# A change to a kernel

A Trainium2 kernel in raw Bass. Each change is traced through the code before it is run; then its result is given, and at the end why.

## The inputs

From the reference program:

~~~python
D_MODEL = 1024
BATCH = 1
SEQ = 256
DEPTH = 2
CHUNK = 64
HEAD_DIM = 64
ROPE_THETA = 10000.0
NORM_EPS = 1e-6
A_GROUPS = 4
A_WIDTH = A_GROUPS * HEAD_DIM
A_BLOCK = 128
B_Q_HEADS = 8
B_KV_HEADS = 2
B_WINDOW = 128
B_WIN_CHUNKS = B_WINDOW // CHUNK
C_HEADS = 4
C_LATENT = 128
C_IDX_HEADS = 4
C_IDX_DIM = 64
C_TOPK_MAX = 256
C_Q_BLOCK = 128
D_GROUPS = 4
D_GROUP_DIM = 64
D_WIDTH = D_GROUPS * D_GROUP_DIM
D_POOL_SIZES = (2, 4, 8, 16)
N_BRANCH = 4
FFN_HIDDEN = ((-(-8 * D_MODEL // 3) + 255) // 256) * 256
IN_SIZES = (
    2 * A_WIDTH,
    B_Q_HEADS * HEAD_DIM,
    B_KV_HEADS * HEAD_DIM,
    B_KV_HEADS * HEAD_DIM,
    C_HEADS * HEAD_DIM,
    C_LATENT,
    C_IDX_HEADS * C_IDX_DIM,
    C_IDX_DIM,
    C_IDX_HEADS,
    D_WIDTH,
    N_BRANCH * D_MODEL,
)
IN_WIDTH = int(sum(IN_SIZES))
kernel_name = 'hybrid_gated_streaming_block'
~~~

The reference program's inputs, by name, type and shape:

~~~text
x: float32 [1, 256, 1024]
positions: int32 [1, 256]
norm_mix: float32 [2, 1024]
w_in: float32 [2, 1024, 6340]
a_v_gain: float32 [2, 256]
a_w_spatial: float32 [2, 4, 128, 128]
a_b_spatial: float32 [2, 4, 128]
a_w_out: float32 [2, 256, 1024]
b_q_gain: float32 [2, 64]
b_k_gain: float32 [2, 64]
b_sinks: float32 [2, 8]
b_w_out: float32 [2, 512, 1024]
c_q_gain: float32 [2, 64]
c_k_gain: float32 [2, 64]
c_latent_gain: float32 [2, 128]
c_w_uk: float32 [2, 128, 64]
c_w_uv: float32 [2, 128, 64]
c_w_out: float32 [2, 256, 1024]
d_w_group: float32 [2, 4, 64, 64]
d_scale: float32 [2, 256]
d_w_out: float32 [2, 256, 1024]
w_o: float32 [2, 1024, 1024]
norm_ffn: float32 [2, 1024]
w_gate_up: float32 [2, 1024, 5632]
w_down: float32 [2, 2816, 1024]
~~~

## The kernel

This version passes the check below. Parts that the changes do not touch are left out, as marked.

~~~python
from contextlib import ExitStack
import numpy as np
import concourse.bass as bass
from concourse import mybir
F32 = mybir.dt.float32
F32R = mybir.dt.float32r
I32 = mybir.dt.int32
ALU = mybir.AluOpType
ACT = mybir.ActivationFunctionType
AX_X = mybir.AxisListType.X
P = 128
D_MODEL = 1024
SEQ = 256
# ... lines 14 to 22 left out
FFN = 2816
TB = SEQ // P
# ... lines 25 to 28 left out
N = 512
PIECES = 4
FC = 256
NF = FFN // FC
# ... lines 33 to 38 left out
PROJ = [("idx", C_LAT, C_ZD - C_LAT), ("kv", C_BK, N), ("bq", C_BQ, N), ("za", C_ZA, N), ("zd", C_ZD, 256)]
BRANCHES = ["A", "D", "B", "C"]
BRANCH_ID = {"A": 0, "B": 1, "C": 2, "D": 3}
OUT_K = {"A": 2, "B": 4, "C": 2, "D": 2}
PAIRS = -(-NF // 2)
def pair_of(j):
# ... lines 45 to 51 stand in the diff
        first[key] = len(units)
        units.extend(parts)
    for j, (name, _, _) in enumerate(PROJ):
        add(("proj", name), [("in", PROJ[j][1], PROJ[j][2], h) for h in range(2)])
    for b in BRANCHES:
        for c in range(2):
            col = C_ZG + BRANCH_ID[b] * D_MODEL + c * N
            add(("gate", b, c), [("in", col, N, h) for h in range(2)])
# ... lines 60 to 74 left out
UNITS, FIRST = plan_units()
NU = len(UNITS)
RING = 5
assert NU % RING == 0
SLOT = []
for kind, _, _, k in UNITS:
# ... lines 81 to 85 left out
ATTN = [("B", 0), ("B", 1), ("C", 0), ("C", 1)]
def turned_blocks(i):
    return 2 if ATTN[i][0] == "B" else ATTN[i][1] + 1
def main_uses():
    uses, pair = [], 0
    def chunk(name):
        nonlocal pair
        for tb in range(TB):
            uses.append(((*name, tb), 2 * pair + tb))
        pair = 1 - pair
    for name, _, _ in PROJ:
# ... lines 97 to 113 left out
def mixer_uses():
    def turned(stage):
        return [((stage, tb, h), (2 + h) if tb == 0 else h) for tb in range(TB) for h in range(2)]
    uses = turned("hT")
    uses += [(("latT",), 1), (("TI", 0), 2), (("TI", 1), 3), (("kv",), 0),
# ... lines 119 to 122 left out
    for i, (m, tb) in enumerate(ATTN):
        if i + 1 < len(ATTN):
            for k in range(2):
                uses.append((("S", i + 1, k), k))
        for k in range(turned_blocks(i)):
            uses.append((("T", i, k), 2 + k))
        uses.append((("Y", i), 3 if m == "B" else (0, 2)[tb]))
# ... lines 130 to 136 stand in the diff
    for name, bank in uses:
        at[name] = (bank, per[bank])
        per[bank] += 1
    return at, per
MAIN, MAIN_PER = numbered(main_uses())
MIX, MIX_PER = numbered(mixer_uses())
# ... lines 143 to 159 left out
QUARTER = 32
QUARTERS = P // QUARTER
MOVES = QUARTERS * QUARTERS
class Signal:
    def __init__(self, sem, per_layer, early=0):
        self.sem, self.per_layer, self.early = sem, per_layer, early
    def nth(self, l, n):
        return self.sem, l * self.per_layer + (n + self.early)
def trunk_kernel(nc, x, positions, norm_mix, w_in, a_v_gain, a_w_spatial, a_b_spatial, a_w_out,
# ... lines 169 to 172 left out
    with ExitStack() as ctx:
# ... lines 174 to 184 left out
        y_ac_hi = sb("y_ac_hi", [P, 2, SEQ], F32R)
        y_ac_lo = sb("y_ac_lo", [P, 2, SEQ], F32R)
        y_d_hi = sb("y_d_hi", [P, 2, SEQ], F32R)
        y_d_lo = sb("y_d_lo", [P, 2, SEQ], F32R)
        y_h_hi = sb("y_h_hi", [P, 4, SEQ], F32R)
        y_h_lo = sb("y_h_lo", [P, 4, SEQ], F32R)
        merged = sb("merged", [P, TB, D_MODEL])
# ... lines 192 to 207 left out
        logits = sb("logits", [P, 4, SEQ])
        probs = sb("probs", [P, 4, SEQ])
# ... lines 210 to 226 left out
        ident = sb("ident", [P, P])
# ... lines 228 to 247 left out
        mix = ctx.enter_context(nc.psum_tensor("mix", [P, 4, N], F32))
        early = []
        def signal(name, per_layer):
            return Signal(sem(name), per_layer)
# ... lines 252 to 268 left out
        place_free = signal("place_free", NU)
        main_full = [signal(f"main_full{b}", MAIN_PER[b]) for b in range(4)]
        main_drained = [signal_from_1(f"main_drained{b}", MAIN_PER[b]) for b in range(4)]
        mix_full = [signal(f"mix_full{b}", MIX_PER[b]) for b in range(4)]
        mix_drained = [signal_from_1(f"mix_drained{b}", MIX_PER[b]) for b in range(4)]
# ... lines 274 to 279 left out
        lat_normed = signal("lat_normed", 1)
        wt_masked = signal("wt_masked", 1)
        roped = {n: signal(f"roped_{n}", 1) for n in "IKQCJ"}
        za_squared = signal("za_squared", 2)
        gelu_arg = signal("gelu_arg", 2)
        gelu_tanh = signal("gelu_tanh", 2)
        gelu_ready = signal("gelu_ready", 2)
        v_normed = signal("v_normed", 1)
        ya_ready = signal("ya_ready", 1)
        y_hi = signal("y_hi", 2 + len(ATTN))
        indexed = signal("indexed", 2)
        merge_product = signal("merge_product", 16)
        row_max = signal("row_max", len(ATTN))
        exp_ready = signal("exp_ready", TB)
# ... lines 294 to 304 stand in the diff
        centred = sem("centred")
        averages = sem("averages")
        const_sin = sem("const_sin")
        gained_tables = {n: signal(f"gained_tables_{n}", 3) for n in "QKJ"}
        stored = sem("stored")
        alone_dve, alone_pe, alone_sp, alone_act = (sem(f"alone_{e}") for e in ("dve", "pe", "sp", "act"))
        def main_bank(*use):
            return MAIN[use][0]
        def mix_bank(*use):
            return MIX[use][0]
# ... lines 315 to 326 left out
        def mix_is_drained(l, *use):
            bank, n = MIX[use]
            return mix_drained[bank].nth(l, n + 1)
        def mix_is_free(l, *use):
            bank, n = MIX[use]
            return mix_drained[bank].nth(l, n)
# ... lines 333 to 368 left out
        def tok(tb):
            return slice(tb * P, (tb + 1) * P)
# ... lines 371 to 388 left out
                for tb in range(TB):
                    OUT_SLOT[b, c, tb] = AT["out", b] if OUT_K[b] == 2 else AT["out", b, c]
        WO = AT["wo", 0]
# ... lines 392 to 415 stand in the diff
        HEADS = {"I": (heads_a, roped_a), "K": (heads_b, roped_b), "Q": (heads_a, roped_a),
                 "C": (heads_c, roped_c)}
        gain_rows = lat_t[0:KT, 0:P]
        angle = logits[:, 0, 0:HD].rearrange("p (t k) -> p t k", t=TB)
        turns, reduced, whole = (logits[:, r, 0:2 * HD].rearrange("p (a t k) -> p a t k", a=2, t=TB) for r in (1, 2, 3))
        block = ctx.enter_context(nc.Block())
        @block.sync
        def _(sp):
            def load_positions():
                sp.dma_start(pos_i[:], positions[0].rearrange("(t p) -> p t", p=P),
                             allow_slow_non_contiguous=True).then_inc(pos_in, 16)
            def load_tokens(tb, h):
                cols = slice(h * N, (h + 1) * N)
                sp.dma_start(xs[:, tb, cols], x[0, tok(tb), cols]).then_inc(x_in[tb][h], 16)
            def load_unit(l, u):
                kind, a, b, h = UNITS[u]
                s = u % RING
                sp.wait_ge(*place_free.nth(l, u + 1)).then_inc(alone_sp, 1)
                rows = slice(h * PIECES * P, (h + 1) * PIECES * P)
# ... lines 435 to 460 left out
                elif kind == "gu":
                    for half in range(2):
                        c0 = half * FFN + a * FC
# ... lines 464 to 470 left out
            def load_gain(l):
                if l == 0:
                    sp.dma_start(gain_rows, norm_mix[0].rearrange("(k p) -> k p", p=P)).then_inc(gain_in.sem, 16)
                    return
                sp.wait_ge(*act_lo_ready.nth(l - 1, 4))
                sp.dma_start(g_mix[:], norm_mix[l].rearrange("(k p) -> p k", p=P),
                             allow_slow_non_contiguous=True).then_inc(gain_in.sem, 16)
            def load_params(l):
# ... lines 479 to 488 left out
                for dst, src in params:
                    sp.dma_start(dst, src, allow_slow_non_contiguous=True).then_inc(params_in.sem, 16)
            def load_late_params(l):
# ... lines 492 to 502 left out
                assert len(params) == N_LATE_PARAMS
                for dst, src in params:
                    sp.dma_start(dst, src, allow_slow_non_contiguous=True).then_inc(late_params_in.sem, 16)
            def load_middle(l):
                sp.wait_ge(*main_is_drained(l, "proj", "kv", 1))
                sp.dma_start(v_mid[0:CHUNK], v_b[CHUNK:P, 0]).then_inc(mid_in.sem, 16)
                sp.dma_start(v_mid[CHUNK:P], v_b[0:CHUNK, 1]).then_inc(mid_in.sem, 16)
            def move_pair(l, j, quarters):
                if quarters[0] == 0:
                    for f in pair_of(j):
                        for tb in range(TB):
                            sp.wait_ge(*mix_is_drained(l, "gu", f, tb))
                    if j > 0:
# ... lines 516 to 523 stand in the diff
            for l in range(DEPTH):
                load_unit(l, 0)
                load_unit(l, 1)
                if l > 0:
                    load_params(l)
                    load_late_params(l)
                for u in range(2, NU):
                    load_unit(l, u)
                    if (l, u) == (0, RING):
                        load_params(0)
                    if (l, u) == (0, RING + 2):
                        load_late_params(0)
                    if u == FIRST["gate", "A", 1] and l + 1 < DEPTH:
# ... lines 537 to 543 stand in the diff
            for tb in range(TB):
                for c in range(2):
                    sp.wait_ge(*main_drained[main_bank("dn", c, tb)].nth(DEPTH, 0))
                    cols = slice(c * N, (c + 1) * N)
                    sp.dma_start(out[0, tok(tb), cols], xs[:, tb, cols]).then_inc(stored, 16)
            sp.wait_ge(stored, 2 * TB * 16)
        @block.gpsimd
        def _(pool):
# ... lines 552 to 557 left out
            for s in range(RING):
                nc.gpsimd.memset(top8[:, s:s + 1], 0.0).then_inc(place_free.sem, 1)
            for k, signal_ in enumerate(early):
                nc.gpsimd.memset(junk[:, k:k + 1], 0.0).then_inc(signal_.sem, 1)
            nc.gpsimd.memset(ident[:], 0.0).then_inc(const_pool, 1)
# ... lines 563 to 584 left out
            nc.gpsimd.tensor_scalar(turns, turns, ROUNDER, None, ALU.subtract).then_inc(const_angles, 1)
# ... lines 586 to 606 left out
            assert done == ANGLE_STEPS
            def gain_tables(l, kind):
# ... lines 609 to 616 left out
                                        g_head[:, g:g + 1, :].to_broadcast([P, TB, HD]), ALU.mult
                                        ).then_inc(gained_tables[kind].sem, 1)
                for a in range(2):
# ... lines 620 to 625 stand in the diff
                for tile, width in ((pool_a, SEQ), (pool_b, P)):
                    nc.gpsimd.affine_select(out=tile[:], in_=tile[:], compare_op=ALU.is_ge, fill=0.0, base=0,
                                            pattern=[[0, len(D_POOLS)], [1, width]], channel_multiplier=-1
# ... lines 629 to 636 left out
            def centred_averages():
# ... lines 638 to 647 left out
                assert done == POOL_CONSTS
            for l in range(DEPTH):
                for name in NORMS:
                    if (l, name) == (0, "mix"):
                        bounded_averages()
                    else:
                        power(l, name)
                    for kind in {"lat": "KQ", "v": "J"}.get(name, ""):
# ... lines 656 to 661 stand in the diff
                act.wait_ge(const_angles, ANGLE_STEPS)
                nc.scalar.activation(sin_t[:, :, 1, :], reduced[:, 0], ACT.Sin).then_inc(const_sin, 1)
                nc.scalar.activation(cos_t[:, :, 0, :], reduced[:, 1], ACT.Sin).then_inc(const_sin, 1)
                act.wait_ge(const_sin, 2)
                nc.scalar.activation(sin_t[:, :, 0, :], sin_t[:, :, 1, :], ACT.Copy, scale=-1.0).then_inc(const_sin, 1)
                nc.scalar.activation(cos_t[:, :, 1, :], cos_t[:, :, 0, :], ACT.Copy).then_inc(const_sin, 1)
            def split(l, u, only=None):
                for half, a, b in halves_of(l, u):
                    if only in (None, half):
                        act.wait_ge(*unit_landed(l, u))
                        nc.scalar.activation(high(u)[:, a:b], arrived(u)[:, a:b], ACT.Copy).then_inc(hi_ready, 1)
# ... lines 673 to 675 left out
            def x_squares(l, name, tb):
# ... lines 677 to 679 left out
                else:
                    for h in range(2):
                        act.wait_ge(x_in[tb][h], 16)
                    for c in range(2):
                        act.wait_ge(*main_drained[main_bank("dn", c, tb)].nth(l, 0))
# ... lines 685 to 694 left out
            def high_gained(l, stage, tb, halves=range(2)):
                for h in halves:
                    act.wait_ge(*mix_is_drained(l, stage, tb, h))
# ... lines 698 to 705 left out
            def project_out(l, name, tb):
# ... lines 707 to 733 left out
                elif name == "bq":
                    act.wait_ge(*mix_is_full(l, "TI", 1))
                    nc.scalar.activation(heads_a[:, tb, :, :], z.rearrange("p (h d) -> p h d", d=HD),
                                         ACT.Copy, scale=r).then_inc(drained, 1)
# ... lines 738 to 741 left out
                elif name == "za":
                    nc.scalar.activation(za[:, tb, :], z, ACT.Copy, scale=r).then_inc(drained, 1)
# ... lines 744 to 746 left out
                else:
                    nc.scalar.activation(zd[:, tb, :], z[:, 0:256], ACT.Copy, scale=r).then_inc(drained, 1)
            def drain(l, dst, *use, src=None, func=ACT.Copy, scale=1.0):
                act.wait_ge(*mix_is_full(l, *use))
                nc.scalar.activation(dst, mix[:, mix_bank(*use), :] if src is None else src, func, scale=scale
                                     ).then_inc(mix_drained[mix_bank(*use)].sem, 1)
            def drain_pairs(l, name, first, banks, last_cols=N):
# ... lines 754 to 767 left out
            def exps(l, i):
                _, tb = ATTN[i]
# ... lines 770 to 772 left out
                if ATTN[i][0] == "B":
                    nc.scalar.activation(row[:, 3, :], row[:, 2, :], ACT.Exp)
                    for odd in range(2):
# ... lines 776 to 780 left out
                        e.then_inc(mix_drained[bank].sem, 1)
# ... lines 782 to 786 left out
            def y_high(l, dst, scale, *use, k=2, n=N):
                act.wait_ge(*mix_is_full(l, *use))
                src = mix[:, mix_bank(*use), 0:n]
                return nc.scalar.activation(dst, src.rearrange("p (k t) -> p k t", k=k), ACT.Copy, scale=scale)
            def steps(l, s):
# ... lines 792 to 801 left out
                if s == PE_AT["kv"]:
# ... lines 803 to 806 left out
                    act.wait_ge(*mix_is_drained(l, "kv"))
# ... lines 808 to 815 left out
                for tb in range(TB):
                    if s == PE_AT[f"idx{tb}"]:
                        if tb == 1:
                            act.wait_ge(*indexed.nth(l, 1))
                        for odd in range(2):
                            drain(l, logits[:, odd::2, 0:keys(tb)], "idx", tb, odd,
# ... lines 822 to 845 left out
                if s == PE_AT["yaT"]:
                    y_high(l, y_ac_hi[:], 0.5, "yaT").then_inc(y_hi.sem, 1)
                if s == PE_AT["ydT"]:
                    for odd in range(2):
                        part = slice(HD * odd, HD * odd + HD)
                        act.wait_ge(*mix_is_full(l, "ydT", odd))
                        for a in range(2):
                            e = nc.scalar.activation(y_d_hi[part, a, :],
                                                     mix[part, mix_bank("ydT", odd), a * SEQ:(a + 1) * SEQ],
                                                     ACT.Copy, scale=s_grp[part, a:a + 1])
                    e.then_inc(y_hi.sem, 1)
                for i, (m, tb) in enumerate(ATTN):
# ... lines 858 to 860 left out
                    if s == Y_AT[i]:
                        if i == 2:
                            act.wait_ge(*main_is_full(l, "out", "A", 1, 1))
                        k = 4 if m == "B" else 2
                        y_high(l, Y[m][0][:, 0:k, tok(tb)], 1.0, "Y", i, k=k, n=k * P).then_inc(y_hi.sem, 1)
                if s == WO:
# ... lines 867 to 882 stand in the diff
                            if f == 0 and tb == 0:
                                act.wait_ge(*scales_ready.nth(l, 2))
                            act.wait_ge(*mix_is_full(l, "gu", f, tb))
                            if f >= 2:
                                act.wait_ge(*mix_is_drained(l, "gu", f - 2, tb))
                            nc.scalar.activation(gates[:, tb, 0, FC * (f % 2):FC * (f % 2) + FC],
                                                 mix[:, mix_bank("gu", f, tb), 0:FC], ACT.Tanh,
                                                 scale=rs_half[:, 1, tb:tb + 1]).then_inc(ffn_tanh.sem, 1)
            for l in range(DEPTH):
                if l == 0:
                    act.wait_ge(warm_in, 1)
                    nc.scalar.activation(act_spare[:], rope_t[:, 0, 0:1], ACT.Copy).then_inc(alone_act, 1)
# ... lines 895 to 932 left out
        def _(dve):
# ... lines 934 to 949 left out
            def split(l, u, only=None):
                for half, a, b in halves_of(l, u):
                    if only in (None, half):
                        dve.wait_ge(*high_part(l, u, half))
                        nc.vector.tensor_tensor(low(u)[:, a:b], arrived(u)[:, a:b], high(u)[:, a:b].bitcast(F32),
                                                ALU.subtract).then_inc(lo_ready, 1)
            def gain_half(l, stage, tb, h):
# ... lines 957 to 961 left out
                nc.vector.tensor_tensor(by4(sq[:, h, :]), by4(mix[:, bank, :]),
                                        over_tokens(gain[:, 4 * h:4 * h + 4]), ALU.mult
                                        ).then_inc(mix_drained[bank].sem, 1)
# ... lines 965 to 969 left out
            def first_low(tb, h):
# ... lines 971 to 978 left out
                dve.wait_ge(*gained_low(0, "hT", tb, h)).then_inc(mix_drained[bank].sem, 1)
# ... lines 980 to 987 left out
            def averages_centred():
                dve.wait_ge(const_pool, POOL_CONSTS)
                for g, w in enumerate(D_POOLS):
                    at = pool_a[:, g, 0:w - 1]
                    nc.vector.tensor_tensor(at, at, ident[:, 0:w - 1], ALU.subtract).then_inc(centred, 1)
            def merged_low(l, tb):
                for h in range(2):
                    bank = mix_bank("mT", tb, h)
                    dve.wait_ge(*act_hi_ready.nth(l, 4 + 2 * tb + h + 1))
                    nc.vector.scalar_tensor_tensor(out=act_lo[:, 4 * h:4 * h + 4, tok(tb)], in0=by4(mix[:, bank, :]),
                                                   scalar=0.5, in1=act_hi[:, 4 * h:4 * h + 4, tok(tb)].bitcast(F32),
                                                   op0=ALU.mult, op1=ALU.subtract
                                                   ).then_inc(mix_drained[bank].sem, 1)
# ... lines 1001 to 1049 left out
            def index_scores(l, tb):
# ... lines 1051 to 1053 left out
                for odd in range(2):
                    dve.wait_ge(*mix_is_drained(l, "idx", tb, odd))
# ... lines 1056 to 1089 left out
            def gated(l):
# ... lines 1091 to 1098 left out
                ins.then_inc(mix_drained[bank].sem, 1)
            def softmax_in(l, i):
# ... lines 1101 to 1116 left out
                for odd in range(2):
                    bank = mix_bank("S", i, odd)
                    nc.vector.tensor_tensor(logits[:, odd::2, 0:keys(tb)], score_view(bank, tb),
                                            mask_c[:, mask_cols(tb)].unsqueeze(1).to_broadcast([P, 2, keys(tb)]),
                                            ALU.add).then_inc(mix_drained[bank].sem, 1)
                for odd in range(2):
                    dve.wait_ge(*mix_is_drained(l, "S", i, odd))
# ... lines 1124 to 1126 left out
            def softmax_out(l, i):
# ... lines 1128 to 1130 left out
                if m == "B":
                    for odd in range(2):
                        dve.wait_ge(*mix_is_drained(l, "S", i, odd))
# ... lines 1134 to 1147 left out
            def y_low(l, n, hi, lo, scale, *use, k=2, cols=N):
                bank = mix_bank(*use)
                dve.wait_ge(*y_hi.nth(l, n))
                nc.vector.scalar_tensor_tensor(out=lo, in0=mix[:, bank, 0:cols].rearrange("p (k t) -> p k t", k=k),
                                               scalar=scale, in1=hi.bitcast(F32), op0=ALU.mult, op1=ALU.subtract
                                               ).then_inc(mix_drained[bank].sem, 1)
# ... lines 1154 to 1168 left out
            def add_residual(l, *use):
                _, c, tb = use
# ... lines 1171 to 1174 left out
            def hidden(l, f, tb):
                bank = mix_bank("gu", f, tb)
                cols = slice(FC * (f % 2), FC * (f % 2) + FC)
                h = gates[:, tb, 1, cols]
                dve.wait_ge(*ffn_tanh.nth(l, 2 * f + tb + 1))
                step(l, nc.vector.scalar_tensor_tensor(out=h, in0=gates[:, tb, 0, cols], scalar=1.0,
                                                       in1=mix[:, bank, 0:FC], op0=ALU.add, op1=ALU.mult))
                for k in range(2):
                    part = slice(k * P, (k + 1) * P)
                    ins = nc.vector.scalar_tensor_tensor(out=hidden_at(f, k, tb), in0=by_quarters(h[:, part]),
                                                         scalar=ffn_scale[:, tb:tb + 1],
                                                         in1=by_quarters(mix[:, bank, FC + k * P:FC + (k + 1) * P]),
# ... lines 1187 to 1207 stand in the diff
                            [(c, tb) for c in range(2) for tb in range(TB)]
                    for c, tb in order:
                        if s == OUT_SLOT[b, c, tb] + 1 and b == "B":
# ... lines 1211 to 1228 left out
                if s == PE_AT["wT"] + 1:
                    dve.wait_ge(*mix_is_drained(l, "wT"))
# ... lines 1231 to 1276 left out
                if s == PE_AT["ydT"]:
                    dve.wait_ge(*y_hi.nth(l, 2))
                    for odd in range(2):
# ... lines 1280 to 1286 left out
                        ins.then_inc(mix_drained[bank].sem, 1)
                if s == PE_AT["yaT"]:
                    y_low(l, 1, y_ac_hi[:], y_ac_lo[:], 0.5, "yaT")
                for i, (m, tb) in enumerate(ATTN):
                    if s == Y_AT[i]:
                        k = 4 if m == "B" else 2
                        hi, lo = Y[m]
# ... lines 1294 to 1310 left out
                if s == WO + 5:
                    mean_of_sums(l, "ffn", D_MODEL)
                    scales(l, "ffn", 1)
# ... lines 1314 to 1330 stand in the diff
                count[0] = merges[0] = 0
                if l == 0:
                    dve.wait_ge(gain_turned, 1)
# ... lines 1334 to 1380 left out
        def _(pe):
            def segment(l, use, parts, tb, hi, lo, releases, first=True, last=True, needs=()):
# ... lines 1383 to 1387 left out
                else:
                    bank = mix_bank(*use)
                    dst, full = mix[:, bank, :], mix_full[bank].sem
                    if first:
                        pe.wait_ge(*mix_is_free(l, *use))
                seen = set()
                for n, (u, piece, k) in enumerate(parts):
# ... lines 1395 to 1405 left out
                    if n == 0 and -1 in releases:
                        ins.then_inc(place_free.sem, 1)
# ... lines 1408 to 1411 left out
                    elif n in releases:
                        ins.then_inc(place_free.sem, 1)
            def first_products(half, kind):
                bank = main_bank("proj", PROJ[0][0], 0)
                _, a, b = halves_of(0, 0)[half]
# ... lines 1417 to 1429 left out
            def turn(l, stage, tb, halves=range(2)):
                src = merged if stage == "mT" else xs
                for h in halves:
# ... lines 1433 to 1439 left out
                    else:
                        pe.wait_ge(*main_drained[main_bank("dn", h, tb)].nth(l, 0))
                    pe.wait_ge(*mix_is_free(l, stage, tb, h))
# ... lines 1443 to 1446 left out
                    ins.then_inc(mix_full[bank].sem, 1)
            def turn_pairs(l, name, first, tile, pairs):
                for k in range((pairs + 1) // 2):
                    use = (name, k) if name != "TC" else (name,)
                    bank = mix_bank(*use)
                    pe.wait_ge(*mix_is_free(l, *use))
# ... lines 1453 to 1457 left out
                    ins.then_inc(mix_full[bank].sem, 1)
            def scores(l, uses, tb, q_pair, k_pair):
                for odd in range(2):
                    pe.wait_ge(*mix_is_free(l, *uses, odd))
                for a in range(2):
                    for odd in range(2):
# ... lines 1464 to 1466 left out
                        if a == 1:
                            ins.then_inc(mix_full[bank].sem, 1)
            def attention(l, s):
                for i, (m, tb) in enumerate(ATTN):
                    if s == Y_AT[i]:
                        bank = mix_bank("Y", i)
                        for k in range(turned_blocks(i)):
                            pe.wait_ge(*mix_is_drained(l, "T", i, k))
                        if m == "B":
                            if i == 1:
                                pe.wait_ge(*mid_in.nth(l, 32))
                            pe.wait_ge(*mix_is_free(l, "Y", i)).then_inc(alone_pe, 1)
# ... lines 1479 to 1489 left out
                            ins.then_inc(mix_full[bank].sem, 1)
# ... lines 1491 to 1498 left out
                        ins.then_inc(mix_full[bank].sem, 1)
                for i, (m, tb) in enumerate(ATTN):
                    if s == S_AT[i]:
# ... lines 1502 to 1504 left out
                        for odd in range(2):
                            pe.wait_ge(*mix_is_free(l, "S", i, odd))
                        for kv in range(2):
                            for cc in range(2):
                                c = 2 * tb + cc
                                for odd in range(2):
# ... lines 1511 to 1520 left out
                                    if part == 3:
                                        ins.then_inc(mix_full[bank].sem, 1)
            def turn_probs(l, s):
                for i, (m, tb) in enumerate(ATTN):
                    if s == T_AT[i]:
                        pe.wait_ge(*probs_ready.nth(l, i + 1))
                        for k in range(turned_blocks(i)):
                            bank = mix_bank("T", i, k)
                            pe.wait_ge(*mix_is_free(l, "T", i, k)).then_inc(alone_pe, 1)
# ... lines 1530 to 1537 left out
            def steps(l, s):
                if s == PE_AT["wT"]:
                    bank = mix_bank("wT")
                    pe.wait_ge(*late_params_in.nth(l, late_params_in.per_layer))
                    pe.wait_ge(*mix_is_free(l, "wT"))
                    for g in range(A_GROUPS):
                        ins = nc.tensor.transpose(mix[:, bank, g * P:(g + 1) * P], w_sp[:, g, :], ident[:])
                    ins.then_inc(mix_full[bank].sem, 1)
                if s == PE_AT["latT"]:
                    bank = mix_bank("latT")
                    pe.wait_ge(*lat_normed.nth(l, 1))
                    pe.wait_ge(*mix_is_free(l, "latT"))
                    for tb in range(TB):
                        ins = nc.tensor.transpose(mix[:, bank, tb * P:(tb + 1) * P], lat[:, tb, :], ident[:])
                    ins.then_inc(mix_full[bank].sem, 1)
# ... lines 1553 to 1555 left out
                if s == PE_AT["kv"]:
                    bank = mix_bank("kv")
                    pe.wait_ge(*mix_is_drained(l, "latT"))
                    pe.wait_ge(*mix_is_free(l, "kv"))
# ... lines 1560 to 1562 left out
                    ins.then_inc(mix_full[bank].sem, 1)
# ... lines 1564 to 1572 left out
                if s == PE_AT["mixed"]:
# ... lines 1574 to 1578 left out
                    pe.wait_ge(*mix_is_free(l, "mixed"))
                    for a in range(2):
                        c0 = a * SEQ
# ... lines 1582 to 1589 left out
                    ins.then_inc(mix_full[bank].sem, 1)
                if s == PE_AT["ydT"]:
                    pe.wait_ge(*mix_is_drained(l, "mixed"))
                    for odd in range(2):
                        pe.wait_ge(*mix_is_free(l, "ydT", odd)).then_inc(alone_pe, 1)
                    for a in range(2):
                        for odd in range(2):
# ... lines 1597 to 1599 left out
                            if a == 1:
                                ins.then_inc(mix_full[bank].sem, 1)
                for tb in range(TB):
                    if s == PE_AT[f"idx{tb}"]:
                        for k in range(2):
                            pe.wait_ge(*mix_is_drained(l, "TI", k))
                        scores(l, ("idx", tb), tb, 0, 2)
                attention(l, s)
                if s == PE_AT["spatial"]:
# ... lines 1609 to 1611 left out
                    pe.wait_ge(*mix_is_free(l, "spatial"))
# ... lines 1613 to 1616 left out
                    ins.then_inc(mix_full[bank].sem, 1)
                if s == PE_AT["yaT"]:
                    bank = mix_bank("yaT")
                    pe.wait_ge(*mix_is_drained(l, "spatial"))
                    pe.wait_ge(*mix_is_free(l, "yaT"))
# ... lines 1622 to 1625 left out
                    ins.then_inc(mix_full[bank].sem, 1)
# ... lines 1627 to 1642 left out
            nc.tensor.matmul(big[:, 2, 0:KT], gain_rows, ident[0:KT, 0:KT], start=True, stop=True).then_inc(gain_turned, 1)
            for l in range(DEPTH):
# ... lines 1645 to 1680 left out
                for b in BRANCHES:
# ... lines 1682 to 1686 left out
                    hi, lo = Y[b]
                    if OUT_K[b] == 2:
# ... lines 1689 to 1691 left out
                        if b == "A":
                            pe.wait_ge(*mix_is_drained(l, "yaT"))
                        elif b == "D":
                            for odd in range(2):
                                pe.wait_ge(*mix_is_drained(l, "ydT", odd))
                        else:
                            pe.wait_ge(*mix_is_drained(l, "Y", 3))
# ... lines 1699 to 1705 left out
                    else:
                        for c in range(2):
                            unit = FIRST["out", b, c]
                            steps(l, AT["out", b, c])
                            if c == 0:
                                pe.wait_ge(*mix_is_drained(l, "Y", 1))
# ... lines 1712 to 1715 left out
                def wo(l, c, tb):
                    parts = [(u0 + 2 * c + h, piece, 4 * h + piece) for h in range(2) for piece in range(PIECES)]
                    releases = {(0, 0): {-1}, (0, 1): set(), (1, 0): {PIECES - 1}, (1, 1): {-1, PIECES - 1}}[tb, c]
                    needs = {PIECES * h: mix_is_drained(l, "mT", tb, h) for h in range(2)} if c == 0 else {}
# ... lines 1720 to 1726 left out
                def gate_up(l, f, tb, halves=(0, 1)):
                    unit = FIRST["gu", f]
                    for h in halves:
                        parts = [(unit + h, piece, 4 * h + piece) for piece in range(PIECES)]
                        releases = set()
                        if tb == 0 and h == 0 and UNITS[unit - 1][0] != "dn":
                            releases = {-1}
                        if tb == 1 and h == 0:
                            releases = {PIECES - 1}
# ... lines 1736 to 1756 stand in the diff
                                releases = {-1}
                            if (tb, c) == (1, 1) and f != DOWN_LAST[-1]:
                                releases = releases | {1}
                            parts = [(unit, 2 * k + c, k0 + k) for k in range(2)]
                            segment(l, ("dn", c, tb), parts, tb, hi, lo, releases, first=f == 0,
                                    last=f == DOWN_LAST[-1])
                gate_up(l, 0, 0, (0,))
                turn(l, "h2T", 1)
                gate_up(l, 0, 0, (1,))
                gate_up(l, 0, 1)
# ... lines 1767 to 1777 stand in the diff
                down(l, DOWN_LAST[0])
                down(l, first, [0])
                down(l, second, [0])
                down(l, first, [1])
                if l + 1 < DEPTH:
                    turn(l + 1, "hT", 0)
                down(l, second, [1])
# ... lines 1785 to 1801 left out
~~~

## The check

Each version is built for the chip and then run in the instruction-level simulator with its race detector on. The run must end, and the outputs must be finite and agree with the reference within bounds. A version can fail by a data race, a semaphore race, a deadlock, NaN or inf, wrong values, a read of memory that it has not written, or a refusal by the build. The simulator fills memory that was never written with NaN and refuses most reads of bytes that still belong to an earlier tile.

## Change 1, to the kernel above

~~~diff
--- before.py
+++ after.py
@@ -45,7 +45,7 @@
     return range(2 * j, min(2 * j + 2, NF))
 LAST = PAIRS - 1
 assert len(pair_of(LAST)) == 1
-DOWN_LAST = [NF - 1, NF - 3, NF - 2]
+DOWN_LAST = [NF - 3, NF - 2, NF - 1]
 def plan_units():
     units, first = [], {}
     def add(key, parts):
@@ -130,7 +130,6 @@
     uses += turned("mT") + turned("h2T")
     for f in range(NF):
         uses += [(("gu", f, tb), 2 * ((f + 1) % 2) + tb) for tb in range(TB)]
-    uses += [(("hid", tb), 2 * (NF % 2) + tb) for tb in range(TB)]
     return uses
 def numbered(uses):
     per, at = [0] * 4, {}
@@ -294,11 +293,11 @@
         probs_ready = signal("probs_ready", len(ATTN))
         merged_ready = signal("merged_ready", 4)
         ffn_tanh = signal("ffn_tanh", 2 * NF)
-        hid_moved = signal("hid_moved", 16 * MOVES * LAST)
-        hid_turned = signal("hid_turned", TB * LAST)
-        hid_hi = signal("hid_hi", TB * LAST)
-        hid_lo = signal("hid_lo", TB * LAST)
-        last_hi = signal("last_hi", TB)
+        hid_moved = signal("hid_moved", 16 * MOVES * (LAST - 1))
+        last_moved = signal("last_moved", 16 * MOVES * 2)
+        hid_turned = signal("hid_turned", TB * PAIRS)
+        hid_hi = signal("hid_hi", TB * PAIRS)
+        hid_lo = signal("hid_lo", TB * PAIRS)
         dve_step = signal("dve_step", DVE_STEPS)
         const_pool = sem("const_pool")
         const_angles = sem("const_angles")
@@ -392,24 +391,26 @@
         STEPS_FIRST = [AT["out", "A"], AT["out", "D"], WO, WO + 3]
         DN = {f: AT["dn", f] for f in range(NF)}
         HID_AT = {f: SLOT[FIRST["gu", f] + 2] for f in range(NF)}
-        MOVE_AT = {j: HID_AT[2 * j + 1] for j in range(LAST)}
-        TURN_AT = {j: MOVE_AT[j] + 3 for j in range(LAST)}
-        EVICT_AT = {j: MOVE_AT[j] + (5 if 0 < j < LAST - 1 else 4) for j in range(LAST)}
-        EVICT_AT[LAST] = DN[NF - 1] - 1
+        MOVE_AT = {j: HID_AT[pair_of(j)[-1]] for j in range(PAIRS)}
+        TURN_AT = {j: MOVE_AT[j] + (3 if j < LAST - 1 else 2) for j in range(PAIRS)}
+        EVICT_AT = {j: MOVE_AT[j] + (3 if j >= LAST - 1 else 5 if j else 4) for j in range(PAIRS)}
         STEPS_FIRST += [EVICT_AT[LAST - 1], EVICT_AT[LAST]]
-        assert all(DN[2 * j] > EVICT_AT[j] > TURN_AT[j] for j in range(LAST))
-        assert all(EVICT_AT[j] > DN[2 * j - 1] for j in range(1, LAST))
+        assert all(DN[2 * j] > EVICT_AT[j] > TURN_AT[j] for j in range(PAIRS))
+        assert all(EVICT_AT[j] > DN[2 * j - 1] for j in range(1, LAST - 1)) and EVICT_AT[LAST] > DN[2 * LAST - 3]
         def pair_rows(j, tb):
             return merged[:, tb, N * (j % 2):N * (j % 2) + N]
         def by_quarters(cols):
             return cols.rearrange("p (b c) -> p b c", b=QUARTERS)
         def hidden_at(f, k, tb):
             rows = pair_rows(f // 2, tb)
-            if f == NF - 1:
-                return by_quarters(rows[:, k * P:(k + 1) * P])
             return rows.rearrange("p (b f k c) -> p f k b c", b=QUARTERS, f=2, k=2)[:, f % 2, k]
-        hid_by_value = probs[:].rearrange("p (t x) (y c) -> p t (x y) c", t=TB, y=2)
         hid_t = probs_t
+        def hid_by_value(j):
+            return (logits if j == LAST else probs)[:].rearrange("p (t x) (y c) -> p t (x y) c", t=TB, y=2)
+        def stationary(j):
+            if j == LAST - 1:
+                return [(0, 2, y_ac_hi, y_ac_lo), (2, 2, y_d_hi, y_d_lo)]
+            return [(0, 2 * len(pair_of(j)), y_h_hi, y_h_lo)]
         def quarter(n):
             return slice(QUARTER * n, QUARTER * n + QUARTER)
         Y = {"A": (y_ac_hi, y_ac_lo), "C": (y_ac_hi, y_ac_lo), "D": (y_d_hi, y_d_lo), "B": (y_h_hi, y_h_lo)}
@@ -516,8 +517,8 @@
                         sp.wait_ge(*hid_turned.nth(l, TB * j))
                 for a in quarters:
                     for b in range(QUARTERS):
-                        c0 = N * (j % 2) + P * b
-                        sp.dma_start(hid_by_value[quarter(b), :, a, :], merged[quarter(a), :, c0:c0 + P]
+                        c0, n = N * (j % 2) + P * b, len(pair_of(j)) * 2 * QUARTER
+                        sp.dma_start(hid_by_value(j)[quarter(b), :, a, 0:n], merged[quarter(a), :, c0:c0 + n]
                                      ).then_inc(hid_moved.sem, 16)
             load_tokens(0, 0)
             load_gain(0)
@@ -537,7 +538,7 @@
                         load_gain(l + 1)
                     if u == FIRST["gate", "A", 0] + 2:
                         load_middle(l)
-                    for j in range(LAST):
+                    for j in range(LAST - 1):
                         for half in range(2):
                             if SLOT[u] == MOVE_AT[j] + RING - 1 + half:
                                 move_pair(l, j, range(2 * half, 2 * half + 2))
@@ -620,6 +621,18 @@
                     nc.gpsimd.tensor_tensor(sin_g[:, place, :, a, :], sin_t[:, :, a, :],
                                             g_head[:, g:g + 1, half * (1 - a):half * (2 - a)].to_broadcast([P, TB, half]),
                                             ALU.mult).then_inc(gained_tables[kind].sem, 1)
+            def move_pair(l, j, quarters):
+                if quarters[0] == 0:
+                    for f in pair_of(j):
+                        for tb in range(TB):
+                            pool.wait_ge(*mix_is_drained(l, "gu", f, tb))
+                    if j == LAST - 1:
+                        pool.wait_ge(*hid_turned.nth(l, TB * j))
+                for a in quarters:
+                    for b in range(QUARTERS):
+                        c0, n = N * (j % 2) + P * b, len(pair_of(j)) * 2 * QUARTER
+                        nc.gpsimd.dma_start(hid_by_value(j)[quarter(b), :, a, 0:n], merged[quarter(a), :, c0:c0 + n]
+                                             ).then_inc(last_moved.sem, 16)
             def bounded_averages():
                 done = POOL_ANGLES
                 pool.wait_ge(averages, N_AVERAGES)
@@ -656,6 +669,8 @@
                         gain_tables(l, kind)
                     if (l, name) == (0, "ck"):
                         centred_averages()
+                for j in (LAST - 1, LAST):
+                    move_pair(l, j, range(QUARTERS))
         @block.scalar
         def _(act):
             def tables():
@@ -867,16 +882,17 @@
                     high_merged(l, 0)
                 if s == WO + 3:
                     high_gained(l, "h2T", 0)
-                for j in range(LAST):
+                for j in range(PAIRS):
                     if s == EVICT_AT[j]:
-                        if j > 0:
+                        if j == LAST:
+                            act.wait_ge(*place_free.nth(l, RING + FIRST["dn", 2 * j - 3] + 1))
+                        elif 0 < j < LAST - 1:
                             act.wait_ge(*place_free.nth(l, RING + FIRST["dn", 2 * j - 1] + 1))
                         for tb in range(TB):
                             act.wait_ge(*hid_turned.nth(l, TB * j + tb + 1))
-                            nc.scalar.activation(y_h_hi[:, :, tok(tb)], hid_t[:, tb], ACT.Copy).then_inc(hid_hi.sem, 1)
-                if s == EVICT_AT[LAST]:
-                    for tb in range(TB):
-                        y_high(l, y_ac_hi[:, :, tok(tb)], 1.0, "hid", tb, n=FC).then_inc(last_hi.sem, 1)
+                            for k, n, hi, _ in stationary(j):
+                                e = nc.scalar.activation(hi[:, 0:n, tok(tb)], hid_t[:, tb, k:k + n], ACT.Copy)
+                            e.then_inc(hid_hi.sem, 1)
                 for f in range(NF):
                     if s == HID_AT[f]:
                         for tb in range(TB):
@@ -1187,21 +1203,19 @@
                                                          op0=ALU.mult, op1=ALU.mult)
                 ins.then_inc(mix_drained[bank].sem, 1)
             def turn_pair(l, j):
-                dve.wait_ge(*hid_moved.nth(l, 16 * MOVES * (j + 1)))
+                dve.wait_ge(*(hid_moved.nth(l, 16 * MOVES * (j + 1)) if j < LAST - 1 else
+                              last_moved.nth(l, 16 * MOVES * (j - LAST + 2))))
+                n = 2 * len(pair_of(j))
                 for tb in range(TB):
-                    nc.vector.transpose(hid_t[:, tb].rearrange("p k (a q) -> p k a q", a=QUARTERS),
-                                        hid_by_value[:, tb].rearrange("p a (k c) -> p k a c", k=4)
+                    nc.vector.transpose(hid_t[:, tb, 0:n].rearrange("p k (a q) -> p k a q", a=QUARTERS),
+                                        hid_by_value(j)[:, tb, :, 0:n * QUARTER].rearrange("p a (k c) -> p k a c", k=n)
                                         ).then_inc(hid_turned.sem, 1)
             def hidden_low(l, j, tb):
                 dve.wait_ge(*hid_hi.nth(l, TB * j + tb + 1))
-                nc.vector.tensor_tensor(y_h_lo[:, :, tok(tb)], hid_t[:, tb], y_h_hi[:, :, tok(tb)].bitcast(F32),
-                                        ALU.subtract).then_inc(hid_lo.sem, 1)
-            def last_low(l, tb):
-                bank = mix_bank("hid", tb)
-                dve.wait_ge(*last_hi.nth(l, tb + 1))
-                nc.vector.tensor_tensor(y_ac_lo[:, :, tok(tb)], mix[:, bank, 0:FC].rearrange("p (k t) -> p k t", k=2),
-                                        y_ac_hi[:, :, tok(tb)].bitcast(F32), ALU.subtract
-                                        ).then_inc(mix_drained[bank].sem, 1)
+                for k, n, hi, lo in stationary(j):
+                    ins = nc.vector.tensor_tensor(lo[:, 0:n, tok(tb)], hid_t[:, tb, k:k + n],
+                                                  hi[:, 0:n, tok(tb)].bitcast(F32), ALU.subtract)
+                ins.then_inc(hid_lo.sem, 1)
             def steps(l, s):
                 for b in BRANCHES:
                     order = [(c, tb) for tb in range(TB) for c in range(2)] if OUT_K[b] == 2 else \
@@ -1314,17 +1328,15 @@
                     dve.wait_ge(*scales_ready.nth(l, 2))
                     step(l, nc.vector.tensor_tensor(ffn_scale[:], rs_half[:, 1, :],
                                                     rstd[:, NORMS.index("ffn"), 0:TB], ALU.mult))
-                for tb in range(TB):
-                    if s == EVICT_AT[LAST]:
-                        last_low(l, tb)
-                    for j in range(LAST):
-                        if s == EVICT_AT[j]:
+                for j in range(PAIRS):
+                    if s == EVICT_AT[j]:
+                        for tb in range(TB):
                             hidden_low(l, j, tb)
                 for f in range(NF):
                     if s == HID_AT[f]:
                         for tb in range(TB):
                             hidden(l, f, tb)
-                for j in range(LAST):
+                for j in range(PAIRS):
                     if s == TURN_AT[j]:
                         turn_pair(l, j)
             for l in range(DEPTH):
@@ -1736,21 +1748,13 @@
                         needs = {0: act_lo_ready.nth(l, 4 + 2 * tb + h + 1)} if f == 0 else {}
                         segment(l, ("gu", f, tb), parts, tb, act_hi, act_lo, releases, first=h == 0, last=h == 1,
                                 needs=needs)
-                def turn_last(l):
-                    for tb in range(TB):
-                        bank = mix_bank("hid", tb)
-                        pe.wait_ge(*mix_is_drained(l, "gu", NF - 1, tb))
-                        pe.wait_ge(*mix_is_free(l, "hid", tb))
-                        for k in range(2):
-                            ins = nc.tensor.transpose(mix[:, bank, k * P:(k + 1) * P],
-                                                      pair_rows(LAST, tb)[:, k * P:(k + 1) * P], ident[:])
-                        ins.then_inc(mix_full[bank].sem, 1)
                 def down(l, f, blocks=range(TB)):
                     unit = FIRST["dn", f]
-                    hi, lo, k0 = (y_ac_hi, y_ac_lo, 0) if f == NF - 1 else (y_h_hi, y_h_lo, 2 * (f % 2))
+                    parts_of = stationary(f // 2)
+                    _, _, hi, lo = parts_of[f % 2 if len(parts_of) > 1 else 0]
+                    k0 = 0 if len(parts_of) > 1 else 2 * (f % 2)
                     for tb in blocks:
-                        pe.wait_ge(*(mix_is_drained(l, "hid", tb) if f == NF - 1 else
-                                     hid_lo.nth(l, TB * (f // 2) + tb + 1)))
+                        pe.wait_ge(*hid_lo.nth(l, TB * (f // 2) + tb + 1))
                         for c in range(2):
                             releases = set()
                             if (tb, c) == (0, 0) and UNITS[unit - 1][0] != "dn":
@@ -1767,11 +1771,7 @@
                 for f in range(1, NF):
                     gate_up(l, f, 0)
                     gate_up(l, f, 1)
-                    if f == NF - 1:
-                        down(l, NF - 5)
-                        turn_last(l)
-                        down(l, NF - 4)
-                    elif f >= 4 and f % 2 == 0:
+                    if f >= 4 and f % 2 == 0:
                         for g in pair_of(f // 2 - 2):
                             down(l, g)
                 first, second = DOWN_LAST[1:]
~~~

### Trace

1. Hunks in order.
- `DOWN_LAST` goes from [10, 8, 9] to [8, 9, 10] (NF = 11, PAIRS = 6, LAST = 5).
- The two "hid" PSUM uses leave `mixer_uses`.
- `hid_moved` shrinks to 16·16·4 per layer. `last_moved` is new, 16·16·2 per layer. `hid_turned`, `hid_hi` and `hid_lo` grow to 12. `last_hi` goes.
- `MOVE_AT`, `TURN_AT` and `EVICT_AT` now cover all 6 pairs. `hid_by_value(j)` is `logits` for pair 5, else `probs`. `stationary(4)` uses y_ac and y_d.
- SP moves pairs 0–3 only. GpSimd gets its own `move_pair` for pairs 4 and 5.
- ACT eviction, DVE turn and low part, and PE `down` are rewritten. `turn_last` goes.

2. Shapes for pair 5. `hidden_at(10, k, tb)` writes, for each b, columns 128b + 32k .. +32 of the half N·(5%2) = 512. The move takes n = 1·2·32 = 64 columns from c0 = 512 + 128b, exactly the written columns. The destination `hid_by_value(5)[quarter(b), :, a, 0:64]` is [32, 2, 64], like the source. The turn reads `0:n * QUARTER` = 0:64 with n = 2. Nothing unwritten is read. The later `stationary(5)` reads only `hid_t[:, tb, 0:2]`, which the turn wrote.

3. Unit order and slots. PE runs gu8, dn4, dn5, gu9, gu10, dn6, dn7, then dn8, dn9, dn10. Each gu has two units and each dn one. The body of the SLOT loop is left out. `SLOT[u] == MOVE_AT[j] + RING - 1 + half` must match one unit each for the SP moves to be issued once, which points to one slot per unit here. Let X be the slot of gu10's first unit. Then HID_AT[9] = X and HID_AT[10] = X+2, the slot of dn6.
   - Pair 4: MOVE = X, TURN = X+2, EVICT = X+3, DN[8] = X+4.
   - Pair 5: MOVE = X+2, TURN = X+4, EVICT = X+5, DN[10] = X+6.
   - The assertions hold: X+4 > X+3 > X+2, X+6 > X+5 > X+4, and EVICT[5] = X+5 > DN[7] = X+3. For pair 1, with gu4 at Z, EVICT = Z+5 > DN[1] = Z+3. The build's own assertions pass with this spacing.

4. Does reuse of the stationary tiles race? Pair 5 overwrites y_h, last read by dn6 and dn7. ACT waits `place_free.nth(l, RING + FIRST["dn", 2 * j - 3] + 1)`, which is dn7, released by its (1,1) segment. Pair 4 writes y_ac and y_d, last read by the output projections. ACT reaches there only after the gu scores it waits on by `mix_is_full(l, "gu", f, tb)`, which PE issued after those projections, and matmuls complete in order. That closes.

5. Is `hid_t` overwritten early? Turn 5 at X+4 follows DVE's `hidden_low(l, 4, tb)` at X+3, which waits `hid_hi`, itself after ACT's reads. Turn 4 at X+2 follows eviction 3 at X-1 (gu8 is at X-6, and X-6+5 = X-1). Both are ordered.

6. Does `merged` get overwritten while a move reads it? f = 10 writes half 1 at X+2, last read by the moves of pair 3. DVE passed turn 3 at X-3, after waiting for all 1024 of that layer's `hid_moved`. Half 0 for f = 8 follows turn 2 in the same way.

7. The GpSimd waits. For pair 4: `mix_is_drained` for gu8 and gu9, then `hid_turned.nth(l, 8)`, so `probs` has been read by turns 0–3. It then issues 16 DMAs, each +16 on `last_moved`. For pair 5 the only waits are gu10's drains for tb 0 and 1, since `if j == LAST - 1` excludes it. Then 16 more DMAs increment the same `last_moved`.
   Question: can pair 5's DMAs be issued before DVE has passed turn 4's wait for 256?

8. DVE at slot X+2. `steps` runs the `hidden(l, f, tb)` loop first, as `s == HID_AT[10]`, and the `turn_pair` loop after it, as `s == TURN_AT[4]`. `hidden(10, tb)` waits `ffn_tanh` and increments `mix_drained`, with no wait on `last_moved`. So gu10's drains are signalled before DVE reaches `last_moved.nth(l, 256)`. ACT's tanh for f = 10 waits on mix and on f = 8's drain, not on the moves either. GpSimd is therefore free to issue pair 5 while pair 4's DMAs are still in flight.
   If slots paired the gu units instead, HID_AT[10] would be X+1, still before turn 4, so the conclusion does not depend on that reading.

9. What the wait can then see. In layer 0, turn 4 waits for 256 with up to 512 increments possible: 256 of pair 4 and 256 of pair 5. The Trainium skill's DMA page states that the 16 engines finish independently and each posts +1, and that when two DMAs in flight share one semaphore a wait can pass through the later one's early completions. Issue on the same GpSimd queue does not order completions. Pair 5's first increments can fill the count while one of pair 4's quarters has not landed in `probs`, and turn 4 would transpose stale columns. In layer 1 the wait is for 768 with the same overlap.

10. Does another line separate them? The SP moves carry, for every j > 0, `sp.wait_ge(*hid_turned.nth(l, TB * j))`, so the prior pair's count was consumed before the next pair's DMAs. The GpSimd version has that only for pair 4. Putting pair 5 in `logits` removes the buffer hazard but not the shared count. The suspicion stands.

11. Remaining places. Turn 5 waits for 512, the layer's full sum, so that wait is unambiguous. Layer 1's pair 4 moves come after turn 5 of layer 0 through `hid_turned`. `logits` is written next in layer 1 behind PE's dn10, hence behind `hid_lo` of pair 5. With `DOWN_LAST[-1]` = 10, the last `main_full` increments come from the last dn segments, and the release rule `f != DOWN_LAST[-1]` moves with it. GpSimd waits only on work that precedes it, so no cycle appears.

12. Weighing. The layout, buffer reuse and slot assertions hold. The fault expected to be met first is at turn 4: a wait on `last_moved` that increments from pair 5's unordered DMAs can satisfy. The stale read of `probs` is its consequence, so a semaphore race is forecast. The remaining doubt is whether the detector takes DMAs of one queue as ordered.

Verdict before the run: it fails with a semaphore race (chance of passing: 12 in 100).

### Result

The version failed with a semaphore race.

~~~text
SemaphoreRace: DVE (I-2639) waits for semaphore $175 last_moved >= 256, which can be met by Pool (I-756) (incremented it to 16), Pool (I-757) (incremented it to 32), Pool (I-758) (incremented it to 48), Pool (I-759) (incremented it to 64), Pool (I-760) (incremented it to 80), Pool (I-761) (incremented it to 96), Pool (I-762) (incremented it to 112), Pool (I-763) (incremented it to 128), Pool (I-764) (incremented it to 144), Pool (I-765) (incremented it to 160), Pool (I-766) (incremented it to 176), Pool (I-767) (incremented it to 192), Pool (I-768) (incremented it to 208), Pool (I-769) (incremented it to 224), Pool (I-770) (incremented it to 240), Pool (I-771) (incremented it to 256) and also by Pool (I-759) (incremented it to 64), Pool (I-760) (incremented it to 80), Pool (I-761) (incremented it to 96), Pool (I-762) (incremented it to 112), Pool (I-763) (incremented it to 128), Pool (I-
~~~

## Trying a fix

Steps 7 to 10 found it: the DVE wait `last_moved` >= 256 is layer 0's turn 4, and the Pool's `I-756` to `I-771` are pair 4's sixteen moves. The alternative set is cut after `I-763`; likely it adds pair 5's moves. Each pair needs its own count.

~~~diff
--- before.py
+++ after.py
@@ -295,5 +295,5 @@
         ffn_tanh = signal("ffn_tanh", 2 * NF)
         hid_moved = signal("hid_moved", 16 * MOVES * (LAST - 1))
-        last_moved = signal("last_moved", 16 * MOVES * 2)
+        last_moved = {j: signal(f"last_moved{j}", 16 * MOVES) for j in (LAST - 1, LAST)}
         hid_turned = signal("hid_turned", TB * PAIRS)
         hid_hi = signal("hid_hi", TB * PAIRS)
@@ -633,5 +633,5 @@
                         c0, n = N * (j % 2) + P * b, len(pair_of(j)) * 2 * QUARTER
                         nc.gpsimd.dma_start(hid_by_value(j)[quarter(b), :, a, 0:n], merged[quarter(a), :, c0:c0 + n]
-                                             ).then_inc(last_moved.sem, 16)
+                                             ).then_inc(last_moved[j].sem, 16)
             def bounded_averages():
                 done = POOL_ANGLES
@@ -1205,5 +1205,5 @@
             def turn_pair(l, j):
                 dve.wait_ge(*(hid_moved.nth(l, 16 * MOVES * (j + 1)) if j < LAST - 1 else
-                              last_moved.nth(l, 16 * MOVES * (j - LAST + 2))))
+                              last_moved[j].nth(l, 16 * MOVES)))
                 n = 2 * len(pair_of(j))
                 for tb in range(TB):
~~~

Turn 4 now counts only pair 4's 256 and turn 5 only pair 5's. Layer 1's moves follow drains that DVE signals after layer 0's turns, so they are ordered after those waits. Pair 5 may still overlap pair 4, since it lands in `logits`. The kernel takes one more semaphore; number 175 is in use, against 256 in hardware. A hidden fault in left-out lines, such as the unit plan, is the main doubt. Chance of passing: 82 in 100.

The patched version failed with a data race.

~~~text
RaceCondition: Single-core race (core 0)
WRITE(probs_t) without proper synchronization with prior op READ(probs_t) which is DVE instruction #427, but this WRITE is only synchronized with DVE instructions through #425.
Prior Instruction I-2644 : DVE TensorTensor wait:S[hid_hi]>=9 out=[dt.float32r@y_ac_lo_set:[[512, 128], [256, 2], [1, 128]]] in=[dt.float32@probs_t_set:[[1024, 128], [1, 256]], dt.float32@y_ac_hi_set:[[512, 128], [256, 2], [1, 128]]] op=AluOpType.subtract 
Current Instruction I-2652 : DVE StreamTranspose wait:S[last_moved5]>=256 out=[dt.float32@probs_t_set:[[1024, 128], [1, 256]]] in=[dt.float32@logits_set:[[1024, 128], [32, 2], [128, 4], [1, 32]]]  update:S[hid_turned]++1
~~~

### A second try, on top of the first

The first fault is gone: the DVE now passes the split waits, and a data race shows that it hid. `I-2644` waits `hid_hi` >= 9, so it is pair 4's first `hidden_low` subtract, instruction #427, reading `hid_t` (`probs_t`). `I-2652` is `turn_pair(l, 5)`, which overwrites it, ordered only through #425. Queue order does not count. Earlier pairs are covered indirectly: their moves wait for gu drains that the DVE signals after the previous `hidden_low`. Pair 5's moves wait for gu10's drains at X+2, but `EVICT_AT[LAST - 1]` is X+3, so `last_moved5` proves nothing about those reads. The new `TURN_AT` and `EVICT_AT` entries set this off. Turn 5 must wait until both blocks' subtracts are done: `hid_lo` at TB * 5 = 10. A wait there, rather than before the moves, leaves pair 5's copies free to overlap.

~~~diff
--- before.py
+++ after.py
@@ -1206,4 +1206,6 @@
                 dve.wait_ge(*(hid_moved.nth(l, 16 * MOVES * (j + 1)) if j < LAST - 1 else
                               last_moved[j].nth(l, 16 * MOVES)))
+                if j == LAST:
+                    dve.wait_ge(*hid_lo.nth(l, TB * j))
                 n = 2 * len(pair_of(j))
                 for tb in range(TB):
~~~

The tenth `hid_lo` increment of the layer is on the last subtract of pair 4, which completes after the three before it, so both transposes of turn 5 follow every DVE read of `hid_t`. ACT's reads precede those subtracts through `hid_hi`. Increments 11 and 12 come after the wait, and the awaited ones stand earlier in the DVE's program, so neither a semaphore race nor a deadlock arises. A similar gap in layer 1 or in left-out lines remains possible. Chance of passing: 84 in 100.

The patched version passed the check.

The run confirms that the two patches together close both reported faults; the split was also run alone and removed only the first. The patched version was not run on a chip. A count for each pair is one cure, not the only one: a Pool wait for turn 4's `hid_turned` before pair 5's moves would also remove the semaphore race, but it would keep those moves from overlapping pair 4's. The `j == LAST` wait orders only turn 5 behind the subtracts of pair 4 and gives up no part of the change: the moves of pairs 4 and 5 may still overlap. One more semaphore is the price. The printed lines show no other place to mend.

## Why change 1 failed

The first rule comes from the message and the Trainium skill's DMA page: an increment that a wait for a count does not count must be ordered after the wait, or after the increments that the wait counts, and DMAs of one queue need not complete in issue order. Before the change, SP waited `hid_turned.nth(l, TB * j)` before every later pair, and pair 5 went through PE.

A chip could read stale data here too: the DMA page reports that two in-flight DMAs sharing one semaphore gave stale reads in one trn2 test program.

The second rule comes from the race message: an overwrite by a compute instruction of what an earlier compute instruction reads needs a semaphore path from that read, or an explicit drain between the two, even when both are DVE instructions, and the place of the two in the program is neither. Before the change only pairs 0 to 4 passed through `hid_t`, and each pair's moves waited for drains that DVE signalled after the previous pair's `hidden_low`; pair 5 never wrote that tile. No run here shows whether a chip would meet this second race.

The trace in hindsight. The forecast was right about the first fault. Steps 7 to 9 decided it and hold. Step 3's one-slot-per-unit spacing rests on the left-out SLOT loop; steps 5 and 6 and the second try's X+2 and X+3 use it, and step 8 checks an alternative only for HID_AT[10]. Step 5's "Both are ordered" does not hold for turn 5: the wait it names orders ACT's reads of `hid_t`, but DVE's own reads there rested on program order, and the second run reported exactly that. The patched version adds the `hid_lo` wait. Step 12's weighing that buffer reuse holds falls with it. Its doubt is settled: the checker does not take DMAs of one GpSimd queue as completing in order.

To carry over. When DMA groups share one semaphore, check that the next group's increments are ordered after the wait on the earlier group, or after all the increments which that wait counts; otherwise give each group its own semaphore. A separate destination buffer does not make an intermediate count unambiguous. Check also whether the old route ordered an engine's overwrite of a tile behind its own earlier reads.
